# A change to a kernel

A Trainium2 kernel in Tile. Each change is traced through the code before it is run; then its result is given, and at the end why.

## The inputs

From the reference program:

~~~python
D_MODEL = 1024
BATCH = 1
SEQ = 256
DEPTH = 2
N_MIXERS = 2
N_LRU = (DEPTH + 1) // 2
N_FOX = DEPTH // 2
D_RNN = D_MODEL
LRU_BLOCKS = 16
LRU_BLOCK_DIM = D_RNN // LRU_BLOCKS
CONV_WIDTH = 4
LRU_C = 8.0
N_HEADS = 16
HEAD_DIM = D_MODEL // N_HEADS
Q_BLOCK = 128
D_FF = 4 * D_MODEL
EPS = 1e-6
NEG_INF = -1e30
DEPTH_2 = 1
SB_WIDTH = D_MODEL // 2
SB_HEAD_DIM = 64
SB_HEADS = SB_WIDTH // SB_HEAD_DIM
SB_BLOCK = 128
HGRN_WIDTH = D_MODEL // 2
HGRN_HEAD_DIM = 128
HGRN_HEADS = HGRN_WIDTH // HGRN_HEAD_DIM
HGRN_CHUNK = 64
N_EXPERTS = 32
TOP_K = 4
D_FF_2 = D_MODEL
SWIGLU_ALPHA = 1.702
SWIGLU_LIMIT = 7.0
EXPERT_BLOCK = 128
DEEPNORM_ALPHA = (2 * DEPTH_2) ** 0.25
DEEPNORM_BETA = (8 * DEPTH_2) ** -0.25
LN_EPS = 1e-5
RMS_EPS = 1e-6
IN_SPLITS = (SB_WIDTH, SB_WIDTH, SB_WIDTH, HGRN_WIDTH, HGRN_WIDTH, HGRN_WIDTH, HGRN_WIDTH, D_MODEL, D_MODEL)
IN_WIDTH = sum(IN_SPLITS)
_drawn_inputs = setup_inputs
def setup_inputs(seed=0):
    out = dict(first_inputs(seed))
    for name, value in second_inputs(seed + 1).items():
        if name != "x":
            out[name + "_2"] = value
    return out
def setup_inputs(seed=0):
    import zlib
    import numpy as np
    out = dict(_drawn_inputs(seed))
    spreads = {}
    factors = {'mix_norm': 3.349,
     'lru_b_r': 3.881,
     'lru_b_i': 2.952,
     'fox_q_gain': 8.0,
     'fox_k_gain': 7.45,
     'hgrn_lb_logits_2': 28.173,
     'hgrn_norm_g_2': 29.556,
     'router_b_2': 16.643,
     'expert_b_up_2': 26.175,
     'expert_b_down_2': 8.0,
     'ln2_b_2': 2.738}
    for name, (base, spread) in spreads.items():
        noise = np.random.default_rng([zlib.crc32(name.encode()), seed]).standard_normal(out[name].shape)
        drawn = base * np.exp(spread * noise) if base else spread * noise
        out[name] = __import__('jax').numpy.asarray(drawn.astype(out[name].dtype))
    for name, factor in factors.items():
        out[name] = (out[name] * factor).astype(out[name].dtype)
    return out
~~~

## The kernel

This version passes the check below. Parts that the changes do not touch are left out, as marked.

~~~python
from contextlib import ExitStack
import numpy as np
import concourse.bass as bass
import concourse.tile as tile
from concourse import mybir
from concourse._compat import with_exitstack
F32 = mybir.dt.float32
F32R = mybir.dt.float32r
BF = mybir.dt.bfloat16
I32 = mybir.dt.int32
U32 = mybir.dt.uint32
U8 = mybir.dt.uint8
AF = mybir.ActivationFunctionType
OP = mybir.AluOpType
AX = mybir.AxisListType
PSUM = bass.MemoryType.PSUM
ds = bass.ds
D = 1024
KT = 8
S = 256
DFF = 4096
NE = 32
EPS = 1e-6
LN_EPS = 1e-5
ALPHA = 2.0 ** 0.25
NEG = -1e30
LEVELS = [128, 64, 32, 16, 8, 4, 2, 1]
SLOTS = 64
NA, NB = 5, 8
WIDE = {4: 1, 9: 2, 14: 3}
MIX_ORDER = [2048, 1536, 3072, 0, 512, 1024, 3584, 4096, 4608, 2560, 5120]
def rank_of_position():
    rest = iter(range(1 + len(WIDE), NE))
    return [0] + [WIDE[p] if p in WIDE else next(rest) for p in range(1, NE)]
VROWS = {}
def _vrows():
    n = 0
    for name, rows in (("mix_norm", 16), ("conv_w", 32), ("conv_b", 8), ("b_r", 8), ("b_i", 8), ("lam", 8),
                       ("mlp_norm", 16), ("norm_g", 4), ("lb", 8), ("q_gain", 1), ("k_gain", 1),
                       ("ln1_g", 8), ("ln1_b", 8)):
        VROWS[name] = n
        n += rows
    return n
NV = _vrows()
CF = {}
# ... lines 46 to 83 left out
def fused(ctx: ExitStack, tc: tile.TileContext, d, out, dbg=None):
# ... lines 85 to 87 left out
    def dump(name, ap):
        if name in dbg:
            pool.dma_start(dbg[name], ap)
    consts = ctx.enter_context(tc.tile_pool(name="consts", bufs=1))
    xpool = ctx.enter_context(tc.tile_pool(name="xpool", bufs=1))
    ps = ctx.enter_context(tc.tile_pool(name="ps", bufs=4, space=PSUM))
    pa = ctx.enter_context(tc.tile_pool(name="pa", bufs=2, space=PSUM))
    rawA = ctx.enter_context(tc.tile_pool(name="rawA", bufs=NA, side="right"))
    raws = [rawA] * NA
    nraw = [0]
    def raw_tile():
        r = raws[nraw[0] % len(raws)].tile([128, 2048], F32, tag="raw", name="raw")
        nraw[0] += 1
        return r
    def mm(name="mm"):
        return ps.tile([128, 512], F32, tag="mm", name=name)
    def acc(name="acc"):
        return pa.tile([128, 1024], F32, tag="acc", name=name)
    x = xpool.tile([128, 2, D], F32, name="x")
    ident = consts.tile([128, 128], F32, name="ident")
    vrow = consts.tile([16, 128], F32, name="vrow")
    ncf = sum(w for _, w in CF.values())
    cf = consts.tile([128, ncf], F32, name="cf")
    cb = consts.tile([128, 416], BF, name="cb")
    um = consts.tile([128, 8, 128], U8, name="um")
    bf_col = consts.tile([128, 1], F32, name="bf_col")
    V = consts.tile([128, 128], F32, name="V")
    def C(name, rows=128):
        o, w = CF[name]
        return cf[:rows, o:o + w]
    def vc(name, i=0):
        return V[:, VROWS[name] + i:VROWS[name] + i + 1]
    dense = ExitStack()
    dense.enter_context(tc.manual_schedule())
    ones = consts.tile([128, 128], F32, name="ones")
    none = consts.tile([128, 128], F32, name="none")
    act.dma_start(vrow, d["mix_norm"].rearrange("l (k p) -> (l k) p", p=128))
    act.dma_start(ident, d["ident"])
    for c in range(2):
        for t in range(2):
            s = slice(c * 512, (c + 1) * 512)
            sp.dma_start(x[:, t, s], d["x"][0, t * 128:(t + 1) * 128, s])
    pool.memset(ones, 1.0)
    pool.memset(none, -1.0)
    ident_b, fox_bias, sb_bias = cb[:, :128], cb[:, 128:256], cb[:, 256:384]
    vrs = {}
    def vput(part, name, ap, c0=0, eng=pool):
        r0 = VROWS[name] - (16 if part == 0 else 80)
        eng.dma_start(vrs[part][r0:r0 + ap.shape[0], c0:c0 + ap.shape[-1]], ap)
    def load_vectors(part):
        vrs[part] = consts.tile([64, 128], F32, name=f"vr{part}")
        if part == 0:
            vput(0, "conv_w", d["lru_conv_w"][0].rearrange("w (k p) -> (w k) p", p=128))
            vput(0, "conv_b", d["lru_conv_b"][0].rearrange("(k p) -> k p", p=128))
            vput(0, "lam", d["lru_lambda"][0].rearrange("(k p) -> k p", p=128))
            vput(0, "b_r", d["lru_b_r"][0].rearrange("(k a) e -> k (a e)", a=2))
            vput(0, "b_i", d["lru_b_i"][0].rearrange("(k a) e -> k (a e)", a=2))
        else:
            pool.memset(vrs[1], 0.0)
            vput(1, "mlp_norm", d["mlp_norm"].rearrange("l (k p) -> (l k) p", p=128))
            vput(1, "norm_g", d["hgrn_norm_g_2"][0].rearrange("(k p) -> k p", p=128))
            vput(1, "lb", d["hgrn_lb_logits_2"].rearrange("l (k p) -> (l k) p", p=128))
            vput(1, "ln1_g", d["ln1_g_2"][0].rearrange("(k p) -> k p", p=128))
            vput(1, "ln1_b", d["ln1_b_2"][0].rearrange("(k p) -> k p", p=128))
            for r in ("q_gain", "k_gain"):
                for half in range(2):
                    vput(1, r, d["fox_" + r], half * 64)
    def turn_vectors(part):
        rows, c0 = (64, 16) if part == 0 else (48, 80)
        p = mm("pv")
        pe.transpose(p[:, :rows], vrs[part][:rows], ident[:rows, :rows])
        dve.tensor_copy(V[:, c0:c0 + rows], p[:, :rows])
    def small_consts(cp):
        pool.dma_start(bf_col[:16], d["fox_b_f"].rearrange("o h -> h o"))
        pool.dma_start(cf, d["cf"])
        cin = cp.tile([128, 1024], F32, name="cin", tag="sq")
        pool.dma_start(cin[:, :416], d["cb"])
        pool.tensor_copy(cb, cin[:, :416])
        cin2 = cp.tile([128, 1024], F32, name="cin2", tag="sq")
        pool.dma_start(cin2, d["um"].rearrange("p a b -> p (a b)"))
        pool.tensor_copy(um.rearrange("p a b -> p (a b)"), cin2)
    def log_sigmoid(pl, z, rows, n, tag):
        t = [pl.tile([128, n], F32, tag=f"{tag}{i}", name=f"{tag}{i}", bufs=1)[:rows] for i in range(4)]
        act.activation(t[0], z, AF.Abs)
        act.activation(t[0], t[0], AF.Exp, scale=-1.0)
        dve.tensor_scalar_add(t[1], t[0], 2.0)
        dve.reciprocal(t[1], t[1])
        dve.tensor_mul(t[0], t[0], t[1])
        dve.tensor_mul(t[1], t[0], t[0])
        dve.tensor_scalar_mul(t[2], t[1], 1.0 / 15.0)
        for c in (13, 11, 9, 7, 5, 3):
            dve.scalar_tensor_tensor(t[2], t[2], 1.0 / c, t[1], op0=OP.add, op1=OP.mult)
        dve.scalar_tensor_tensor(t[2], t[2], 1.0, t[0], op0=OP.add, op1=OP.mult)
        dve.tensor_scalar_min(t[3], z, 0.0)
        dve.scalar_tensor_tensor(t[3], t[2], -2.0, t[3], op0=OP.mult, op1=OP.add)
        return t[3]
    def rsqrt(pl, v, shape, tag, bufs=2):
        y = pl.tile(shape, F32, tag=tag + "y", name=tag + "y", bufs=bufs)
        t = pl.tile(shape, F32, tag=tag + "t", name=tag + "t", bufs=bufs)
        dve.tensor_scalar(y.bitcast(I32), v.bitcast(I32), -0.5, 1597463007.0, op0=OP.mult, op1=OP.add)
        for _ in range(3):
            dve.tensor_mul(t, v, y)
            dve.scalar_tensor_tensor(t, t, -0.5, y, op0=OP.mult, op1=OP.mult)
            dve.scalar_tensor_tensor(y, t, 1.5, y, op0=OP.add, op1=OP.mult)
        return y
    def split(dst_h, dst_l, src):
        act.copy(dst_h, src)
        dve.tensor_sub(dst_l, src, dst_h.bitcast(F32))
    hpool = dense.enter_context(tc.tile_pool(name="hpool", bufs=1))
    wpool = dense.enter_context(tc.tile_pool(name="wpool", bufs=4))
    npool = dense.enter_context(tc.tile_pool(name="npool", bufs=2))
    plan = []
    raw_of, half_of = {}, {}
    state = {"loaded": 0, "split": 0, "used": 0, "share": False}
    def load_ahead(n):
        while state["loaded"] < min(n, len(plan)):
            i = state["loaded"]
            r = raw_tile()
            ap, k = plan[i]
            rv = r.rearrange("p (k c) -> p k c", k=k)
            if i == 0:
                for j in range(2):
                    sp.dma_start(rv[:, j * k // 2:(j + 1) * k // 2], ap[:, j * k // 2:(j + 1) * k // 2])
            else:
                sp.dma_start(rv, ap)
            raw_of[i] = r
            state["loaded"] += 1
    def split_to(h):
        while state["split"] <= min(h, 2 * len(plan) - 1):
            n = state["split"]
            i, j = divmod(n, 2)
            load_ahead(i + NA)
            wh = wpool.tile([128, 1024], F32R, tag="wh", name="wh")
            wl = wpool.tile([128, 1024], F32R, tag="wl", name="wl")
            src = raw_of[i][:, j * 1024:(j + 1) * 1024]
            act.copy(wh, src)
            (pool if j and state["share"] else dve).tensor_sub(wl, src, wh.bitcast(F32))
            k, c = plan[i][1], 2048 // plan[i][1]
            half_of[n] = [(wh[:, q * c:(q + 1) * c], wl[:, q * c:(q + 1) * c]) for q in range(k // 2)]
            state["split"] += 1
    class Weights:
        def __init__(self, chunks):
            self.at = []
            for ap, k in chunks:
                i = state["used"]
                assert str(plan[i]) == str((ap, k)), (i, plan[i], ap)
                state["used"] += 1
                self.at += [(2 * i + j // (k // 2), j % (k // 2)) for j in range(k)]
        def half(self, k):
            return self.at[k][0]
        def __getitem__(self, k):
            h, j = self.at[k]
            split_to(h + 2)
            return half_of[h][j]
    def cols_of(w, c0):
        return [(w[r:r + 512, c0:c0 + 512].rearrange("(k p) c -> p k c", p=128), 4) for r in range(0, D, 512)]
    def rows_of(w, r0, rows):
        return [(w[r:r + 256, :].rearrange("(k p) c -> p k c", p=128), 2) for r in range(r0, r0 + rows, 256)]
    def quarter_of(w, c0):
        return [(w[:, c0:c0 + 256].rearrange("(k p) c -> p k c", p=128), 8)]
    def branch_of(w, g):
        return [(w[:, g * 512:g * 512 + 512].rearrange("(k p) c -> p k c", p=128), 4)]
    def col_weights(w, c0):
        return Weights(cols_of(w, c0))
    def row_weights(w, r0, rows):
        return Weights(rows_of(w, r0, rows))
    def make_plan():
        w = d["lru_w_in"][0]
        for c0 in (D, D + 512, 0, 512):
            plan.extend(cols_of(w, c0))
        plan.extend(rows_of(d["lru_w_out"][0], 0, D))
        for layer in range(2):
            w1, w2 = d["mlp_w1"][layer], d["mlp_w2"][layer]
            plan.extend(cols_of(w1, 0))
            for g in range(8):
                if g < 7:
                    plan.extend(cols_of(w1, (g + 1) * 512))
                plan.extend(rows_of(w2, g * 512, 512))
            if layer == 0:
                w = d["fox_w_in"][0]
                for g in range(6):
                    if g < 4:
                        for j in range(3):
                            plan.extend(quarter_of(w, j * D + g * 256))
                    if g >= 2:
                        plan.extend(rows_of(d["fox_w_out"][0], 256 * (g - 2), 256))
        for c0 in MIX_ORDER:
            plan.extend(cols_of(d["w_in_2"][0], c0))
        for n in ("w_branch_sb_2", "w_branch_hgrn_2"):
            for g in range(2):
                plan.extend(branch_of(d[n][0], g))
        plan.extend(rows_of(d["w_out_2"][0], 0, D))
    make_plan()
    def three(out_ap, lh, ll, rh, rl, first, last):
        pe.matmul(out_ap, lh, rh, start=first, stop=False, skip_group_check=True)
        pe.matmul(out_ap, lh, rl, start=False, stop=False, skip_group_check=True)
        pe.matmul(out_ap, ll, rh, start=False, stop=last, skip_group_check=True)
    def run_hook(w, k, nk, hooks):
        if hooks and (k == nk - 1 or w.half(k + 1) != w.half(k)):
            i = w.half(k) - w.half(0)
            if i < len(hooks) and hooks[i]:
                hooks[i]()
    def proj_fm(w, hH, hL, nk=KT, hooks=None, banks=None):
        if banks is None:
            p = acc("pf").rearrange("p (a t) -> p a t", a=4)
            banks = [p[:, 0:2], p[:, 2:4]]
        else:
            p = None
        for k in range(nk):
            wh, wl = w[k]
            for f in range(4):
                three(banks[f // 2][:, f % 2, :], wh[:, f * 128:(f + 1) * 128], wl[:, f * 128:(f + 1) * 128],
                      hH[:, k, :], hL[:, k, :], k == 0 and f % 2 == 0, k == nk - 1)
            run_hook(w, k, nk, hooks)
        return p
    def proj_tm(p, w, hH, hL, n, hooks=None):
        for k in range(KT):
            wh, wl = w[k]
            for t in range(2):
                three(p[:, t], hH[:, k, t * 128:(t + 1) * 128], hL[:, k, t * 128:(t + 1) * 128],
                      wh, wl, k == 0 and (t == 0 or n > 256), k == KT - 1)
            run_hook(w, k, KT, hooks)
        return p
    def accum(a, w, aH, aL, steps, first, hooks=None):
        for n, (i, k) in enumerate(steps):
            wh, wl = w[i]
            for t in range(2):
                for c in range(2):
                    s = slice(c * 512, (c + 1) * 512)
                    three(a[t][:, s], aH[:, k, t * 128:(t + 1) * 128], aL[:, k, t * 128:(t + 1) * 128],
                          wh[:, s], wl[:, s], first and n == 0, False)
            run_hook(w, i, 1 << 30, hooks) if n + 1 < len(steps) else None
    def last_blocks(a, w, aH, aL, steps, fresh=False):
        split_to(w.half(steps[-1][0]) + 2)
        def block(t, c):
            s = slice(c * 512, (c + 1) * 512)
            for n, (i, k) in enumerate(steps):
                wh, wl = w[i]
                three(a[t][:, s], aH[:, k, t * 128:(t + 1) * 128], aL[:, k, t * 128:(t + 1) * 128],
                      wh[:, s], wl[:, s], fresh and n == 0, n == len(steps) - 1)
            return a[t][:, s]
        return block
    def turn(block, scale_col):
        hH = hpool.tile([128, KT, S], F32R, tag="hH", name="hH")
        hL = hpool.tile([128, KT, S], F32R, tag="hL", name="hL")
        ss = npool.tile([128, 2, 2], F32, name="ss")
        banks = [mm("pT").rearrange("p (a t) -> p a t", a=2) for _ in range(KT // 2)]
        def m(t, c):
            if block:
                p = block(t, c)
                s = slice(c * 512, (c + 1) * 512)
                return lambda: dve.tensor_add(x[:, t, s], x[:, t, s], p)
            return lambda: None
        def tr(t, c):
            for k in range(4 * c, 4 * c + 4):
                pe.transpose(banks[k // 2][:, k % 2, t * 128:(t + 1) * 128], x[:, t, k * 128:(k + 1) * 128], ident)
        def evac(k2):
            p = banks[k2]
            if scale_col is None:
                act.copy(hH[:, 2 * k2:2 * k2 + 2, :], p)
                dve.tensor_sub(hL[:, 2 * k2:2 * k2 + 2, :], p, hH[:, 2 * k2:2 * k2 + 2, :].bitcast(F32))
            else:
                for a in range(2):
                    k = 2 * k2 + a
                    act.activation(hH[:, k, :], p[:, a, :], AF.Copy, scale=scale_col(k))
                for a in range(2):
                    k = 2 * k2 + a
                    dve.scalar_tensor_tensor(hL[:, k, :], p[:, a, :], scale_col(k), hH[:, k, :].bitcast(F32),
                                             op0=OP.mult, op1=OP.subtract)
        def sq(t, c):
            if scale_col is not None:
                junk = npool.tile([128, 512], F32, name="junk", bufs=1)
                act.activation(junk, x[:, t, c * 512:(c + 1) * 512], AF.Square, accum_out=ss[:, t, c:c + 1])
        m(0, 0)()
        m(1, 0)()
        tr(0, 0)
        add = m(0, 1)
        tr(1, 0)
        add()
        evac(0)
        add = m(1, 1)
        add()
        evac(1)
        tr(0, 1)
        tr(1, 1)
        if not block:
            split_to(0)
        evac(2)
        if not block:
            split_to(1)
        evac(3)
        if not block:
            split_to(2)
        for c in range(2):
            for t in range(2):
                sq(t, c)
        return hH, hL, ss
    def norm_scale(ss):
        v = npool.tile([128, 2], F32, name="v")
        dve.tensor_reduce(v, ss, AX.X, OP.add)
        dve.tensor_scalar(v, v, 1.0 / D, EPS, op0=OP.mult, op1=OP.add)
        r = rsqrt(npool, v, [128, 2], "rs")
        dg = npool.tile([128, 2, 128], F32, name="dg", bufs=1)
        for t in range(2):
            dve.tensor_scalar_mul(dg[:, t], ident, r[:, t:t + 1])
        return r, dg
    def norm_rows(dg):
        p = mm("prb")
        for t in range(2):
            pe.matmul(p[:, t * 128:(t + 1) * 128], ones, dg[:, t], start=(t == 0), stop=True, skip_group_check=True)
        rB = npool.tile([128, S], F32, name="rB")
        act.copy(rB, p[:, :S])
        return rB
    def over(rB, n):
        return rB[:, None, :].to_broadcast([128, n, S])
    p_ = mm("pv")
    pe.transpose(p_[:, :16], vrow[:16], ident[:16, :16])
    dve.tensor_copy(V[:, :16], p_[:, :16])
    load_ahead(NA)
    act.preload_act_table_set("exp_and_others")
    mlp_pool = ExitStack()
    mp = mlp_pool.enter_context(tc.tile_pool(name="mlp", bufs=2, reuse_waits="tile"))
    with tc.tile_pool(name="lru", bufs=1) as lp:
        hH, hL, ss = turn(None, lambda k: vc("mix_norm", k))
        load_vectors(0)
        xb = lp.tile([128, KT, S + 3], F32, name="xb")
        pool.memset(xb[:, :, :3], 0.0)
        wg = {}
        for n in ("r", "i"):
            wg[n] = lp.tile([128, KT, 128], F32, name="wg" + n)
            pool.memset(wg[n], 0.0)
            blocks = d["lru_w_" + n][0].rearrange("(j a) d e -> a d j e", a=2)
            for a in range(2):
                pool.dma_start(wg[n][a * 64:(a + 1) * 64, :, a * 64:(a + 1) * 64], blocks[a])
        load_vectors(1)
        w_in = d["lru_w_in"][0]
        xc = lp.tile([128, KT, S], F32, name="xc")
        rr = lp.tile([128, KT, S], F32, name="rr")
        ii = lp.tile([128, KT, S], F32, name="ii")
        aa = lp.tile([128, KT, S], F32, name="aa")
        gb = lp.tile([128, KT, S], F32, name="gb")
        gt = [lp.tile([128, 4, S], F32, name=f"gt{g}", tag=f"gt{g}") for g in range(2)]
        four = [slice(4 * g, 4 * g + 4) for g in range(2)]
        def conv_first(g):
            for j0 in range(4 * g, 4 * g + 4, 2):
                for j in (j0, j0 + 1):
                    act.activation(xc[:, j], xb[:, j, 0:S], AF.Identity, scale=vc("conv_w", j),
                                   bias=vc("conv_b", j))
                    act.activation(aa[:, j], xb[:, j, 1:1 + S], AF.Copy, scale=vc("conv_w", 8 + j))
                pool.tensor_add(xc[:, j0:j0 + 2], xc[:, j0:j0 + 2], aa[:, j0:j0 + 2])
        def conv(j0):
            for w in range(2, 4):
                for j in (j0, j0 + 1):
                    dve.scalar_tensor_tensor(xc[:, j], xb[:, j, w:w + S], vc("conv_w", 8 * w + j),
                                             xc[:, j], op0=OP.mult, op1=OP.add)
        def gates(g):
            for n, dst in (("r", rr), ("i", ii)):
                for b in range(2):
                    p = mm("pg").rearrange("p (a t) -> p a t", a=2)
                    for a in range(2):
                        j = 4 * g + 2 * b + a
                        pe.matmul(p[:, a, :], wg[n][:, j, :], xc[:, j, :], start=(a == 0), stop=True,
                                  skip_group_check=True)
                    for a in range(2):
                        j = 4 * g + 2 * b + a
                        act.activation(dst[:, j], p[:, a, :], AF.Sigmoid, bias=vc("b_" + n, j))
            pool.tensor_mul(ii[:, four[g]], ii[:, four[g]], xc[:, four[g]])
        def gelu_in(g, p):
            dve.tensor_mul(gb[:, four[g]], p, over(rB, 4))
        def gelu_mid(g):
            s = four[g]
            if g == 0:
                pool.tensor_mul(gt[g], gb[:, s], gb[:, s])
            else:
                act.activation(gt[g], gb[:, s], AF.Square)
            dve.tensor_scalar(gt[g], gt[g], 0.044715, 1.0, op0=OP.mult, op1=OP.add)
            (pool if g == 0 else dve).tensor_mul(gt[g], gt[g], gb[:, s])
        def gelu_out(g):
            act.activation(gt[g], gt[g], AF.Tanh, scale=0.7978845608028654)
            dve.scalar_tensor_tensor(gb[:, four[g]], gt[g], 1.0, gb[:, four[g]], op0=OP.add, op1=OP.mult)
        def decay(g):
            s = four[g]
            for j in range(4 * g, 4 * g + 4):
                act.activation(aa[:, j], rr[:, j], AF.Exp, scale=c8[:, j:j + 1])
            for j in range(4 * g, 4 * g + 4):
                act.activation(rr[:, j], rr[:, j], AF.Tanh, scale=n8[:, j:j + 1])
            act.activation(xc[:, s], aa[:, s], AF.Square)
        def decay_end(g):
            s = four[g]
            dve.scalar_tensor_tensor(rr[:, s], xc[:, s], 1.0, rr[:, s], op0=OP.add, op1=OP.mult)
        def scan(g):
            s = four[g]
            dve.tensor_mul(ii[:, s], ii[:, s], rr[:, s])
            dve.memset(aa[:, s, 0:1], 0.0)
            flat = [q[:, s].rearrange("p j t -> p (j t)") for q in (rr, aa, ii)]
            dve.tensor_tensor_scan(flat[0], flat[1], flat[2], 0.0, op0=OP.mult, op1=OP.add)
        def lru_out(g):
            s = four[g]
            dve.scalar_tensor_tensor(rr[:, s], rr[:, s], 0.5, gb[:, s], op0=OP.mult, op1=OP.mult)
            split(yH[:, s], yL[:, s], rr[:, s])
        lam = V[:, VROWS["lam"]:VROWS["lam"] + 8]
        c8 = lp.tile([128, 8], F32, name="c8")
        n8 = lp.tile([128, 8], F32, name="n8")
        def decay_rates():
            ls = log_sigmoid(lp, lam, 128, 8, "ls")
            dve.tensor_scalar_mul(c8, ls, 8.0)
            dve.tensor_scalar_mul(n8, ls, -8.0)
        rs = []
        def early():
            turn_vectors(0)
            rs.extend(norm_scale(ss))
# ... lines 499 to 509 left out
        yH = lp.tile([128, KT, S], F32R, name="yH", tag="xb")
        yL = lp.tile([128, KT, S], F32R, name="yL")
        gelu_in(0, p)
        decay_end(0)
        def root(g):
            act.activation(rr[:, four[g]], rr[:, four[g]], AF.Sqrt)
# ... lines 516 to 532 left out
    def mlp(layer, h, scale_col, middle=None):
        hH, hL, ss = h
        a = [acc(), acc()]
        NG = DFF // 512
        hid = {}
        def up(g):
# ... lines 539 to 545 left out
            aH = mp.tile([128, 4, S], F32R, name="aH")
            aL = mp.tile([128, 4, S], F32R, name="aL")
            for b in range(2):
                r = mp.tile([128, 2, S], F32, name="r")
                q = mp.tile([128, 2, S], F32, name="q")
# ... lines 551 to 571 left out
    fp = fox_pool.enter_context(tc.tile_pool(name="fox", bufs=2, reuse_waits="tile"))
    w_in = d["fox_w_in"][0]
    wf = fp.tile([128, KT, 128], F32, name="wf", bufs=1)
    wfH = fp.tile([128, KT, 128], F32R, name="wfH", bufs=1)
    wfL = fp.tile([128, KT, 128], F32R, name="wfL", bufs=1)
    qg = fp.tile([128, 1], F32, name="qg", bufs=1)
    qz = [fp.tile([128, 2, 2, S], F32, name=f"qz{g}", bufs=1) for g in range(2)]
    parts = fp.tile([128, S], BF, name="parts", bufs=1)
# ... lines 580 to 585 left out
    def fox_prepare():
        split(wfH, wfL, wf)
        dve.tensor_scalar_mul(qg, vc("q_gain"), 0.125)
# ... lines 589 to 592 left out
    def fox_gate():
        p = mm("pfg")
        for k in range(KT):
            three(p[:, :S], wfH[:, k, :], wfL[:, k, :], hH[:, k, :], hL[:, k, :], k == 0, k == KT - 1)
        return p
    def fox_gate_end(p):
        z = fp.tile([16, S], F32, name="zf", bufs=1)
        dve.tensor_mul(z, p[:16, :S], rB[:16])
        dve.tensor_scalar_add(z, z, bf_col[:16])
        return z
    def fox_decay(z):
        pz = mm("pzT").rearrange("p (t h) -> p t h", h=16)
        for t in range(2):
            pe.transpose(pz[:, t], z[:, t * 128:(t + 1) * 128], ident[:16, :16])
        zt = fp.tile([128, 32], F32, name="zt", bufs=1)
        dve.tensor_copy(zt, pz[:, 0:2].rearrange("p t h -> p (t h)"))
        return log_sigmoid(fp, zt, 128, 32, "lf").rearrange("p (t h) -> p t h", t=2)
    def fox_cumsum(lf):
        pc = mm("pcs")
        pe.matmul(pc[:16, :128], lf[:, 0], C("upto"), start=True, stop=True, skip_group_check=True)
        pe.matmul(pc[:16, 128:256], lf[:, 0], ones, start=False, stop=False, skip_group_check=True)
        pe.matmul(pc[:16, 128:256], lf[:, 1], C("upto"), start=False, stop=True, skip_group_check=True)
        c = fp.tile([16, 2, S], F32, name="c", bufs=1)
        dve.tensor_copy(c[:, 0], pc[:16, :S])
        dve.tensor_copy(parts[0:16], c[:, 0])
        dve.tensor_sub(c[:, 1], c[:, 0], parts[0:16])
        dve.tensor_copy(parts[32:48], c[:, 1])
        z = fp.tile([16, S], F32, name="zf", bufs=1)
        dve.tensor_copy(z, parts[32:48])
        dve.tensor_sub(c[:, 1], c[:, 1], z)
        dve.tensor_copy(parts[64:80], c[:, 1])
    def quarter(c0):
        return Weights(quarter_of(w_in, c0))
    qk, qkn, kT, v, ex, oo = {}, {}, {}, {}, {}, {}
    def fox_qk(g, j, hooks=None):
        if j == 0:
            qk[g] = acc("pqk").rearrange("p (j t c) -> p j t c", j=2, t=2)
        proj_tm(qk[g][:, j], quarter(j * D + g * 256), hH, hL, 256, hooks)
    def head_norm(g):
        p = qk[g].rearrange("p j t c -> p (j t c)")
        sq = fp.tile([128, 16, 64], F32, name="sq")
        ms = fp.tile([128, 16], F32, name="ms")
        pv = p.rearrange("p (n e) -> p n e", e=64)
        act.activation(sq, pv, AF.Square)
        dve.tensor_reduce(ms, sq, AX.X, OP.add)
        mv = ms.rearrange("p (j t h) -> p j t h", j=2, t=2)
        for t in range(2):
            dve.tensor_scalar(mv[:, :, t], mv[:, :, t], r2[:, t:t + 1], EPS, op0=OP.mult, op1=OP.add)
        y = rsqrt(fp, ms, [128, 16], "hr")
        yv = y.rearrange("p (j t h) -> p j t h", j=2, t=2)
        for t in range(2):
            dve.tensor_scalar_mul(yv[:, :, t], yv[:, :, t], r[:, t:t + 1])
        return sq, pv, y
    def head_scale(g, st):
        sq, pv, y = st
        dve.tensor_mul(sq, pv, y[:, :, None].to_broadcast([128, 16, 64]))
        qkn[g] = sq
    def head_turn(g):
        sq = qkn.pop(g)
        kT[g] = fp.tile([128, 2, S], F32, name="kT", bufs=2)
        for j in range(2):
            o = mm("pqT").rearrange("p (a t) -> p a t", a=2)
            for t in range(2):
                for pr in range(2):
                    h = 8 * j + 4 * t + 2 * pr
                    pe.transpose(o[:, pr, t * 128:(t + 1) * 128], sq[:, h:h + 2, :].rearrange("p a e -> p (a e)"),
                                 ident)
            if j == 0:
                for h in range(2):
                    act.activation(qz[g % 2][64 * h:64 * h + 64, :, h, :], o[64 * h:64 * h + 64], AF.Copy,
                                   scale=qg[64 * h:64 * h + 64])
            else:
                dve.tensor_scalar_mul(kT[g], o, vc("k_gain"))
    def fox_v(g, hooks=None):
        o = proj_tm(mm("pv").rearrange("p (t c) -> p t c", t=2), quarter(2 * D + g * 256), hH, hL, 256, hooks)
        v[g] = fp.tile([128, 2, 256], F32, name="v", bufs=2)
        for t in range(2):
            act.activation(v[g][:, t], o[:, t], AF.Copy, scale=r[:, t:t + 1])
    cols = (slice(0, 128), slice(128, 384))
    def scores(g, pr):
        ps_ = acc("pS").rearrange("p (h s) -> p h s", h=2)
        for t in range(2):
            n = 128 * (t + 1)
            for h in range(2):
                hd = 4 * g + 2 * pr + h
                p = ps_[:, h, 128 * t:128 * t + n]
                pe.matmul(p, qz[g % 2][:, pr, h, t * 128:(t + 1) * 128], kT[g][:, pr, :n],
                          start=(t == 0), stop=False, skip_group_check=True)
                pe.matmul(p, cb[:, 384 + hd:385 + hd].to_broadcast([128, 128]), parts[:, :n],
                          start=False, stop=False, skip_group_check=True)
                pe.matmul(p, parts[:, t * 128:(t + 1) * 128],
                          cb[:, 400 + hd:401 + hd].to_broadcast([128, n]),
                          start=False, stop=False, skip_group_check=True)
                pe.matmul(p[:, t * 128:], ident_b, fox_bias, start=False, stop=True, skip_group_check=True)
        nm = fp.tile([128, 2, 2], F32, name="nm")
        sm = fp.tile([128, 2, 2], F32, name="sm")
        e = fp.tile([128, 2, 384], F32, name="e")
        for t in range(2):
            dve.tensor_reduce(nm[:, t], ps_[:, :, cols[t]], AX.X, OP.max, negate=True)
            for h in range(2):
                act.activation(e[:, h, cols[t]], ps_[:, h, cols[t]], AF.Exp, bias=nm[:, t, h:h + 1],
                               accum_out=sm[:, t, h:h + 1])
        ex[g, pr] = (e, sm)
    def softmax(g, pr):
        e, sm = ex[g, pr]
        dve.reciprocal(sm, sm)
        for h in range(2):
            for t in range(2):
                dve.tensor_scalar_mul(e[:, h, cols[t]], e[:, h, cols[t]], sm[:, t, h:h + 1])
    pts = {}
    def turn_weights(g, pr):
        e, _ = ex.pop((g, pr))
        pts[g, pr] = []
        for h in range(2):
            p = mm("pPT").rearrange("p (b t) -> p b t", b=4)
            for b in range(3):
                pe.transpose(p[:, b], e[:, h, b * 128:(b + 1) * 128], ident)
            pt = fp.tile([128, 3, 128], F32, name="pt")
            act.copy(pt, p[:, :3])
            pts[g, pr].append(pt)
    def values(g, pr):
        o = mm("pO")
        pt = pts.pop((g, pr))
        for h in range(2):
            vs = v[g][:, :, (2 * pr + h) * 64:(2 * pr + h) * 64 + 64]
            pe.matmul(o[64 * h:64 * h + 64, :S], vs[:, 0], pt[h][:, 0:2], start=True, stop=False,
                      skip_group_check=True)
            pe.matmul(o[64 * h:64 * h + 64, 128:S], vs[:, 1], pt[h][:, 2], start=False, stop=True,
                      skip_group_check=True)
        if pr == 0:
            oo[g] = (fp.tile([128, 2, S], F32R, name="oH", bufs=2), fp.tile([128, 2, S], F32R, name="oL", bufs=2))
        split(oo[g][0][:, pr], oo[g][1][:, pr], o[:, :S])
    def fox_add(g):
        w = row_weights(d["fox_w_out"][0], 256 * g, 256)
        oH, oL = oo.pop(g)
        def part(t):
            for c in range(2):
                s = slice(c * 512, (c + 1) * 512)
                p = mm("pW")
                for k in range(2):
                    wh, wl = w[k]
                    three(p, oH[:, k, t * 128:(t + 1) * 128], oL[:, k, t * 128:(t + 1) * 128],
                          wh[:, s], wl[:, s], k == 0, k == 1)
                dve.tensor_add(x[:, t, s], x[:, t, s], p)
        return part
    state["share"] = True
    it = {}
    pz = fox_gate()
    def scales():
        it["r"], it["dg"] = norm_scale(ss)
        it["r2"] = fp.tile([128, 2], F32, name="r2", bufs=1)
        dve.tensor_mul(it["r2"], it["r"], it["r"])
        dve.tensor_scalar_mul(it["r2"], it["r2"], 1.0 / 64)
    fox_qk(0, 0, [scales])
    r, r2 = it["r"], it["r2"]
    rB = norm_rows(it["dg"])
    z = fox_gate_end(pz)
    def decays():
        it["lf"] = fox_decay(z)
    fox_qk(0, 1, [decays])
    st = head_norm(0)
    head_scale(0, st)
    fox_v(0, [lambda: fox_cumsum(it["lf"])])
    head_turn(0)
    fox_qk(1, 0)
    for g in range(3):
        scores(g, 0)
        fox_qk(g + 1, 1, [lambda: softmax(g, 0)])
        turn_weights(g, 0)
        scores(g, 1)
        values(g, 0)
        softmax(g, 1)
        st = head_norm(g + 1)
        fox_v(g + 1, [lambda: head_scale(g + 1, st)])
        turn_weights(g, 1)
        if g > 0:
            part = fox_add(g - 1)
            part(0)
            values(g, 1)
            if g == 2:
                head_turn(3)
            part(1)
        if g < 2:
            fox_qk(g + 2, 0, [lambda: (values(0, 1) if g == 0 else None, head_turn(g + 1))])
    scores(3, 0)
    scores(3, 1)
    softmax(3, 0)
    part = fox_add(2)
    part(0)
    turn_weights(3, 0)
    softmax(3, 1)
    values(3, 0)
    part(1)
    turn_weights(3, 1)
    state["share"] = False
    values(3, 1)
    w = row_weights(d["fox_w_out"][0], 768, 256)
    oH, oL = oo.pop(3)
    h = turn(last_blocks([acc(), acc()], w, oH, oL, [(0, 0), (1, 1)], fresh=True), lambda k: vc("mlp_norm", 8 + k))
    dump("x3", x)
    h = mlp(1, h, None)
    dump("x4", x)
    fox_pool.close()
    mlp_pool.close()
    with tc.tile_pool(name="mixo", bufs=1, reuse_waits="tile") as mo_, ExitStack() as attn:
        mp = attn.enter_context(tc.tile_pool(name="mix", bufs=1, reuse_waits="tile"))
        w_in = d["w_in_2"][0]
        xH, xL, _ = h
        oH = [mo_.tile([128, 4, S], F32R, name=f"ooH{i}") for i in range(2)]
        oL = [mo_.tile([128, 4, S], F32R, name=f"ooL{i}") for i in range(2)]
        gates = [mo_.tile([128, KT, S], F32, name=f"gate{i}") for i in range(2)]
        kT = mp.tile([128, 4, S], F32, name="skT")
        sv = mp.tile([128, 2, 512], F32, name="sv")
        hi = mp.tile([128, 2, 512], F32, name="hi")
        qz = mp.tile([128, 4, 2, S], F32, name="sqz")
        pool.memset(qz[64:128, :, 0, :], 0.0)
        pool.memset(qz[0:64, :, 1, :], 0.0)
        restart = mp.tile([128, 4 * S], U8, name="restart")
        pool.memset(restart, 1)
        scT = mp.tile([128, 4, 3, 128], F32, name="scT")
        pool.memset(scT[:, :, 0:2], 0.0)
        lb = mp.tile([128, 4], F32, name="lbt")
        ub = mp.tile([128, 4], F32, name="ubt")
        lt = mp.tile([128, 8], F32, name="lt")
        def fm(c0, hooks=None):
            return proj_fm(col_weights(w_in, c0), xH, xL, hooks=hooks)
        def tmj(c0, hooks=None):
            return proj_tm(acc("pt").rearrange("p (t c) -> p t c", t=2), col_weights(w_in, c0), xH, xL, 512,
                           hooks=hooks)
        def lower_bound():
            l0 = V[:, VROWS["lb"]:VROWS["lb"] + 4]
            l1 = V[:, VROWS["lb"] + 4:VROWS["lb"] + 8]
            dve.tensor_max(ub, l0, l1)
            dve.tensor_sub(lt[:, :4], l0, ub)
            dve.tensor_sub(lt[:, 4:], l1, ub)
            act.activation(lt, lt, AF.Exp)
            dve.tensor_add(ub, lt[:, :4], lt[:, 4:])
            dve.reciprocal(ub, ub)
            dve.tensor_mul(lb, lt[:, :4], ub)
            dve.tensor_scalar(ub, lb, -1.0, 1.0, op0=OP.mult, op1=OP.add)
        hq = mp.tile([128, 4, S], F32, name="hq")
        hk = mp.tile([128, 4, S], F32, name="hk")
        lf = mp.tile([128, 4, S], F32, name="lf")
        sg = mp.tile([128, 4, S], F32, name="sg")
        p = fm(2048, hooks=[lower_bound])
        act.activation(hk, p, AF.Sigmoid)
        for j in range(4):
            dve.tensor_scalar(lf[:, j], hk[:, j], ub[:, j:j + 1], lb[:, j:j + 1], op0=OP.mult, op1=OP.add)
        dve.tensor_scalar(hk, lf, -1.0, 1.0, op0=OP.mult, op1=OP.add)
        p = fm(1536)
        act.activation(sg, p, AF.Sigmoid)
        dve.tensor_mul(hq, p, sg)
        p = fm(3072)
        sg = mp.tile([128, 4, S], F32, name="sg")
        act.activation(sg, p, AF.Sigmoid)
        for j in range(4):
            dve.tensor_scalar_mul(sg[:, j], sg[:, j], vc("norm_g", j))
        act.preload_act_table_set("natural_log_exp_and_others")
        act.activation(lf, lf, AF.Ln)
        zzs = {}
        def halves(ap, m):
            return ap.rearrange("p h (b m) -> p (h b) m", m=m).rearrange("p (n two) m -> p n two m", two=2)
        def prepare(li):
            m = LEVELS[li]
            nb = S // (2 * m)
            zz = mp.tile([128, 4, S], F32, name="zz", bufs=2)
            if m == 1:
                cum = lf
            else:
                cum = mp.tile([128, 4, S], F32, name="cum", bufs=2)
# ... lines 863 to 890 left out
        def diagonal():
            for t in range(2):
                p = mm("pG").rearrange("p (h t) -> p h t", h=4)
                for hd in range(4):
                    pe.matmul(p[:, hd], hk[:, hd, t * 128:(t + 1) * 128], hq[:, hd, t * 128:(t + 1) * 128],
                              start=(hd == 0), stop=True, skip_group_check=True)
                dve.copy_predicated(scT[:, :, t], um[:, 7][:, None, :].to_broadcast([128, 4, 128]), p)
        hs = {}
        def hgrn_out():
            ms = mp.tile([128, 8], F32, name="oms")
            po = [mm("pHO").rearrange("p (h e) -> p h e", h=4) for _ in range(2)]
            for t in range(2):
# ... lines 903 to 912 left out
                osq = mp.tile([128, 4, 128], F32, name="osq", tag="zz", bufs=2)
# ... lines 914 to 916 left out
        def hgrn_norm():
            ms, po = hs["ms"], hs["po"]
            dve.tensor_scalar(ms, ms, 1.0 / 128, EPS, op0=OP.mult, op1=OP.add)
            rr = rsqrt(mp, ms, [128, 8], "om", bufs=1)
            hs["on"] = []
            for t in range(2):
                on = mp.tile([128, 4, 128], F32, name="on", tag="zz", bufs=2)
                dve.tensor_mul(on, po[t], rr[:, 4 * t:4 * t + 4, None].to_broadcast([128, 4, 128]))
                hs["on"].append(on)
        def hgrn_turn():
            for t in range(2):
                p = mm("pHT").rearrange("p (h t) -> p h t", h=4)
                for hd in range(4):
                    pe.transpose(p[:, hd], hs["on"][t][:, hd], ident)
                s = slice(t * 128, (t + 1) * 128)
                dve.tensor_mul(sg[:, :, s], sg[:, :, s], p)
                split(oH[1][:, :, s], oL[1][:, :, s], sg[:, :, s])
        sb = {}
        def sb_logits(pr):
            for h in range(2):
# ... lines 937 to 941 left out
                u = mp.tile([128, 3, 128], F32, name="sbu", bufs=2)
# ... lines 943 to 945 left out
                sf = mp.tile([128, 3, 128], F32, name="sbs", bufs=2)
                dve.scalar_tensor_tensor(sf, z, 0.0, u, op0=OP.max, op1=OP.add)
                pool.tensor_mul(sf[:, 0:2], sf[:, 0:2], C("before")[:, None, :].to_broadcast([128, 2, 128]))
                sb[pr, h] = (p, sf)
        def sb_sums(pr):
            for h in range(2):
                p, sf = sb[pr, h]
                for b in range(3):
                    pe.matmul(p[:, b], C("nge"), sf[:, b], start=False, stop=False, skip_group_check=True)
                pe.matmul(p[:, 2], none, sf[:, 1], start=False, stop=False, skip_group_check=True)
                for b in range(2):
                    pe.matmul(p[:, b], ident_b, sb_bias, start=False, stop=True, skip_group_check=True)
                w = mp.tile([128, 3, 128], F32, name="sbw", tag="sbu", bufs=2)
                act.activation(w, p[:, :3], AF.Exp)
                sb[pr, h] = w
        def sb_values(pr):
            o = mm("pO")
            for h in range(2):
                w = sb.pop((pr, h))
                hd = 2 * pr + h
                vs = sv[:, :, hd * 64:hd * 64 + 64]
                oo = o[64 * h:64 * h + 64]
                pe.matmul(oo[:, 0:128], vs[:, 0], w[:, 0], start=True, stop=False, skip_group_check=True)
                pe.matmul(oo[:, 128:256], vs[:, 0], w[:, 2], start=False, stop=False, skip_group_check=True)
                pe.matmul(oo[:, 128:256], vs[:, 1], w[:, 1], start=False, stop=True, skip_group_check=True)
            split(oH[0][:, pr], oL[0][:, pr], o[:, :S])
# ... lines 972 to 981 left out
            def middle(s=s):
                sb_sums(s)
                level(2 + s)
# ... lines 985 to 1000 left out
        mH = hpool.tile([128, KT, S], F32R, tag="hH", name="mH")
        mL = hpool.tile([128, KT, S], F32R, tag="hL", name="mL")
        def branch(i, g, wn, hooks=None):
            s = slice(4 * g, 4 * g + 4)
            p = proj_fm(Weights(branch_of(d[wn][0], g)), oH[i], oL[i], 4, hooks=hooks)
            dve.tensor_mul(gates[i][:, s], gates[i][:, s], p)
            if i == 1:
                dve.tensor_add(gates[1][:, s], gates[0][:, s], gates[1][:, s])
                split(mH[:, s], mL[:, s], gates[1][:, s])
# ... lines 1010 to 1013 left out
        rawB = ctx.enter_context(tc.tile_pool(name="rawB", bufs=NB, side="right", reuse_waits="tile"))
# ... lines 1015 to 1031 left out
    mo = ctx.enter_context(tc.tile_pool(name="moe", bufs=1))
    ro = ctx.enter_context(tc.tile_pool(name="route", bufs=1))
    h1 = x
    def normalise(wk, src, dst):
        st = wk.tile([128, 2, 6], F32, name="st")
        for h in range(2):
            dve.bn_stats(st[:, h], src[:, h * 512:(h + 1) * 512])
        mv = wk.tile([128, 2], F32, name="mv")
        dve.bn_aggr(mv, st.rearrange("p a b -> p (a b)"))
        v = wk.tile([128, 1], F32, name="lv")
        dve.tensor_scalar_add(v, mv[:, 1:2], LN_EPS)
        r = rsqrt(wk, v, [128, 1], "ln")
        n = wk.tile([128, 1], F32, name="lm")
# ... lines 1045 to 1047 left out
    rw = ro.tile([128, KT, NE], F32, name="rw")
    pool.dma_start(rw, d["router_w_2"][0].rearrange("(k p) e -> p k e", p=128))
    rb = ro.tile([128, NE], F32, name="rb")
    pool.dma_start(rb, d["router_b_2"].to_broadcast([128, NE]))
    bup = mo.tile([128, 2 * D], F32, name="bup")
# ... lines 1053 to 1055 left out
    bdn = ro.tile([128, D], F32, name="bdn")
# ... lines 1057 to 1059 left out
    ob = ro.tile([128, 128], BF, name="ob")
    pool.memset(ob, 1.0)
    before_b = ro.tile([128, 128], BF, name="before_b")
    pool.tensor_copy(before_b, C("before"))
    Q = mo.tile([128, NE], F32, name="Q")
    pool.memset(Q, 0.0)
    RGT = ro.tile([128, 2, S], F32, name="RGT")
# ... lines 1067 to 1070 left out
    h1T = ro.tile([128, KT, S], F32, name="h1T")
# ... lines 1072 to 1081 left out
    lgT = ro.tile([128, S], F32, name="lgT")
# ... lines 1083 to 1086 left out
    lg = ro.tile([128, 2, NE], F32, name="lg")
# ... lines 1088 to 1090 left out
    m8 = ro.tile([128, 2, 8], F32, name="m8")
    i8 = ro.tile([128, 2, 8], U32, name="i8")
    f8 = ro.tile([128, 2, 8], F32, name="f8")
# ... lines 1094 to 1096 left out
    gv = ro.tile([128, 2, 4], F32, name="gv")
    gn = ro.tile([128, 2], F32, name="gn")
    gs = ro.tile([128, 2], F32, name="gs")
# ... lines 1100 to 1103 left out
    oh = ro.tile([128, 2, 4, NE], F32, name="oh")
    og = ro.tile([128, 2, 4, NE], F32, name="og")
# ... lines 1106 to 1108 left out
    M = ro.tile([128, 2, NE], F32, name="M")
    dve.tensor_reduce(M, oh.rearrange("p t j e -> p t e j"), AX.X, OP.add)
    Mb = ro.tile([128, 2, NE], BF, name="Mb")
# ... lines 1112 to 1121 left out
    RG = mo.tile([128, 2, 2, NE], F32, name="RG")
# ... lines 1123 to 1136 left out
    yacc = mo.tile([128, 2, D], F32, name="yacc")
    RP = mo.tile([128, 2, 2, NE], F32, name="RP")
    ids = mo.tile([1, 2, NE], I32, name="ids")
    cnt = mo.tile([32, 1], F32, name="cnt")
    def rank_experts():
        krow = ro.tile([32, NE], F32, name="krow")
        dve.scalar_tensor_tensor(krow, pr[:32, 2], 32.0, C("tie", 32), op0=OP.mult, op1=OP.add)
        dve.memset(krow[:, 0:1], 1e6)
        kcol = ro.tile([32, 1], F32, name="kcol")
# ... lines 1146 to 1148 left out
        rk = ro.tile([32, 1], F32, name="rk")
        tmp32 = ro.tile([32, NE], F32, name="tmp32")
# ... lines 1151 to 1167 left out
    def start_sum():
        for t in range(2):
            for c in range(2):
                s = slice(c * 512, (c + 1) * 512)
                p = mm("pbd")
                pe.matmul(p, RGT[:, 1, t * 128:(t + 1) * 128], bdn[:, s], start=True, stop=True)
                dve.scalar_tensor_tensor(yacc[:, t, s], h1[:, t, s], ALPHA, p, op0=OP.mult, op1=OP.add)
    ov = mo.tile([1, 2 * NE], F32, name="ov")
    ovt = mo.tile([128, 2, 2, 2 * NE], F32, name="ovt")
    ovq = mo.tile([128, 2 * NE], F32, name="ovq")
    cum = ro.tile([1, 2 * NE], F32, name="ovcum")
    eq = ro.tile([1, 16, 2 * NE], BF, name="oveq")
    lst = mo.tile([1, 16], I32, name="ovlst")
    novi = mo.tile([1, 1], I32, name="novi")
    def list_overflow():
# ... lines 1183 to 1197 left out
        lstf = ro.tile([1, 16], F32, name="lstf")
# ... lines 1199 to 1201 left out
    wk = ctx.enter_context(tc.tile_pool(name="moewk", bufs=2))
    def batch(units):
        n = len(units)
        P = wk.tile([128, 2, 4, SLOTS], F32, name="P", bufs=1)
        G = wk.tile([128, 2, 4, SLOTS], F32, name="G", bufs=1)
        for u, (rc, gc, s0) in enumerate(units):
            dve.tensor_tensor(P[:, :, u], C("slots")[:, None, s0:s0 + SLOTS].to_broadcast([128, 2, SLOTS]),
                              rc.to_broadcast([128, 2, SLOTS]), op=OP.is_equal)
            dve.tensor_tensor(G[:, :, u], P[:, :, u], gc.to_broadcast([128, 2, SLOTS]), op=OP.mult)
        xT = wk.tile([128, KT, 4 * SLOTS], F32, name="xT")
# ... lines 1212 to 1219 left out
        GT = wk.tile([128, 2, S], F32, name="GT")
# ... lines 1221 to 1227 left out
    def load_expert(e):
        ups, dns = [], []
        for k in range(KT):
            r = raw_tile()
            sp.dma_start(r, w_up[ds(e, 1), k * 128:(k + 1) * 128, :].rearrange("o p c -> (o p) c"))
            ups.append(r)
        for k in range(4):
            r = raw_tile()
            sp.dma_start(r.rearrange("p (k c) -> p k c", k=2),
                         w_dn[ds(e, 1), k * 256:(k + 1) * 256, :].rearrange("o (k p) c -> p (o k) c", p=128))
            dns += [r[:, 0:1024], r[:, 1024:2048]]
        return ups, dns
    Y2 = {}
    def run_units(units, w, sel, done, ready=False):
# ... lines 1242 to 1260 left out
        for hp in hps:
            hv = hp.rearrange("p (j two) -> p j two", two=2)
            xg = wk.tile([128, 512], F32, name="xg", bufs=1)
            xl = wk.tile([128, 512], F32, name="xl", bufs=1)
            sgm = wk.tile([128, 512], F32, name="sgm", bufs=1)
# ... lines 1266 to 1273 left out
            aT = wk.tile([128, 4, 128], F32, name="aT")
            act.copy(aT, p)
            aTs.append(aT)
        for aT, (bt, u, no) in zip(aTs, units):
# ... lines 1278 to 1284 left out
            if no % 2 == 0 and not ready:
                Y2[0] = wk.tile([128, D], F32, name="y2")
# ... lines 1287 to 1292 left out
    def combine(bt, q, y2):
        GT = bt[1]
        for t in range(2):
            for c in range(2):
                p = mm("pC")
                pe.matmul(p, GT[:, q, t * 128:(t + 1) * 128], y2[:, c * 512:(c + 1) * 512], start=True, stop=True)
                dve.tensor_add(yacc[:, t, c * 512:(c + 1) * 512], yacc[:, t, c * 512:(c + 1) * 512], p)
# ... lines 1300 to 1305 left out
    def get_batch(n):
        i = max(b for b in range(len(firsts)) if firsts[b] <= n)
        if i not in batches and firsts[i] < len(units):
            us = []
            for pos, j in units[firsts[i]:firsts[i + 1]]:
                src = RG if pos == 0 else RP
                us.append((src[:, 0, :, pos:pos + 1], src[:, 1, :, pos:pos + 1], j * SLOTS))
            batches[i] = batch(us)
        return batches.get(i), n - firsts[i]
# ... lines 1315 to 1318 left out
    y0 = wk.tile([128, D], F32, name="y2")
# ... lines 1320 to 1337 left out
    ln2 = wk.tile([128, 2, D], F32, name="xT")
# ... lines 1339 to 1341 left out
    with tc.For_i(0, n_over, 1) as i:
        v = nc.values_load(lst[0:1, ds(i, 1)], engines=[mybir.EngineType.SP, mybir.EngineType.DVE], min_val=0,
                           max_val=2 * NE - 1)
        rc = wk.tile([128, 2, 2, 1], F32, name="rc")
        sc = wk.tile([128, 1], F32, name="sc")
# ... lines 1347 to 1360 left out
_INS = ['x', 'mix_norm', 'mlp_norm', 'mlp_w1', 'mlp_w2', 'lru_w_in', 'lru_conv_w', 'lru_conv_b', 'lru_w_r', 'lru_b_r',
# ... lines 1362 to 1365 left out
def kernel(**inputs):
# ... lines 1367 to 1373 left out
    for name, a in values.items():
        arrays[f"in_{name}_dram"] = a
        args[name] = nc.dram_tensor(f"in_{name}_dram", a.shape, mybir.dt.from_np(a.dtype), kind="ExternalInput").ap()
    out = nc.dram_tensor("out_0_dram", (1, S, D), F32, kind="ExternalOutput").ap()
# ... lines 1378 to 1382 left out
~~~

## The check

Each version is built for the chip and then run in the instruction-level simulator with its race detector on. The run must end, and the outputs must be finite and agree with the reference within bounds. A version can fail by a data race, a semaphore race, a deadlock, NaN or inf, wrong values, a read of memory that it has not written, or a refusal by the build. The simulator fills memory that was never written with NaN and refuses most reads of bytes that still belong to an earlier tile. Tile gives a tile its slot at its first write; tiles of one tag take their slots in the order in which the code first writes them, while other ready work may be reordered; a deadlock over slots is found when the kernel is built.

## Change 1, to the kernel above

~~~diff
--- before.py
+++ after.py
@@ -237,7 +237,7 @@
             return self.at[k][0]
         def __getitem__(self, k):
             h, j = self.at[k]
-            split_to(h + 2)
+            split_to(h + 3)
             return half_of[h][j]
     def cols_of(w, c0):
         return [(w[r:r + 512, c0:c0 + 512].rearrange("(k p) c -> p k c", p=128), 4) for r in range(0, D, 512)]
~~~

### Trace

1. The diff has one hunk. In `Weights.__getitem__`, `split_to(h + 2)` becomes `split_to(h + 3)`. It touches the tags `wh` and `wl` of `wpool` (`bufs=4`, shape [128, 1024], F32R), `state["split"]`, `half_of`, and through `load_ahead(i + NA)` the tag `raw` of `rawA` (`bufs=NA`, 5). No PSUM bank, shape, operand or written semaphore changes.

2. Slot count. Each pass of `split_to` makes one `wh` and one `wl`, written by `act.copy(wh, src)` and `tensor_sub(wl, src, wh.bitcast(F32))`. Tiles of one tag are first written in code order, and here the halves are last read in that order too, so half n needs half n-4 released. After `w[k]` on half h, the old code had written h..h+2, and the fourth slot could still hold h-1. The new code has written h..h+3, so every reader of h-1 must be able to finish before that write.

3. First trips. `turn(None, ...)` runs `split_to(0)`, `(1)`, `(2)`: halves 0 to 2. `cols_of` gives chunks with k=4, so the halves by k are 0,0,1,1,2,2,3,3. The projection calls are left out (lines 499 to 509); the printed `proj_fm` and `proj_tm` both fetch `w[k]` and use it at once. At k=0, `split_to(3)` takes the fourth slot. At k=2, h=1, `split_to(4)` needs half 0, whose matmuls at k=0,1 are already traced. At k=6, h=3, half 6 needs half 2, read at k=4,5. No cycle arises here.

4. Middle and last trips. `quarter_of` has k=8, four steps per half, still ascending, so the rule of step 3 holds. `accum` finishes all four blocks of a step before the next `w[i]`. At the end `min(h, 2 * len(plan) - 1)` stops the lookahead.

5. Raw tiles. `load_ahead(i + NA)` loads chunks up to i+4. Chunk i+4 takes the slot of chunk i-1, whose halves 2i-2 and 2i-1 were split before n=2i. That holds for any lookahead. The tag `raw` closes.

6. Which callers return to an earlier half? `part(t)` in `fox_add` loops `for c`, then `for k in range(2): wh, wl = w[k]`. `rows_of` has k=2, so `k // 2` is 1 and w[0], w[1] are halves H and H+1. All four (t, c) blocks read both. `block` in `last_blocks` has the same form.

7. Numbers for `fox_add(0)`. Plan chunks: lru_w_in 8, lru_w_out 4, MLP layer 0 has 2 + 7×4 + 2 = 32, so fox starts at chunk 44. g=0 takes 44 to 46, g=1 47 to 49, g=2 50 to 52, and the first `fox_w_out` rows are chunk 53: H = 106. The loop agrees: at g=1, `fox_v(2)` uses chunk 52, then `fox_add(0)`. `fox_v(2)` ends on half 105, so the split now stands at 108, with 105 to 108 in the slots.

8. `part(0)`, c=0, k=0: `split_to(109)` needs half 105, fully read. The slots hold 106 to 109. At k=1: `split_to(110)` traces `act.copy` into a new `wh` and needs half 106 released. In the old code this was `split_to(109)`, exactly four live halves. Half 106 still has readers traced later: c=1 of `part(0)` and both blocks of `part(1)`.

9. Can those readers run while the copy waits? The Trainium skill, PSUM — Partial Sum Buffer, states that the ScalarE and VectorE queues are strict FIFO. The dense part runs under `dense.enter_context(tc.manual_schedule())`, read here as keeping the written order on each engine. Between `part(0)` and `part(1)` stands `values(g, 1)`, ending in `split(...)`: `act.copy(dst_h, src)` sits on ScalarE behind the waiting copy of half 110. `part(1)` itself needs oH and oL of group 0, not those of group 1, so the question moves to PSUM.

10. Tag `mm` has 4 slots. After the waiting copy the code takes: pW (t0, c1), pO of `values(1, 1)`, pW (t1, c0), pW (t1, c1), with pW (t0, c0) open. The pW tiles are released by `dve.tensor_add` on VectorE. With `state["share"]` true, half 110 has j=0, so its `tensor_sub` is on VectorE, traced before the first `dve.tensor_add`, and it waits on `wh` 110. Every later add queues behind it. pW (t0,c0), pW (t0,c1), pO and pW (t1,c0) fill the four slots and none is released. pW (t1,c1) gets no bank, so its k=0 matmuls, readers of half 106, never run. Half 106 stays held, half 110 gets no slot: a closed cycle.

11. Remaining places. At g=2, `head_turn(3)` adds two more `mm` tiles before `part(1)`, tightening the same cycle. `last_blocks` after `values(3, 1)` has it too: `w[1]` requests H+4 while block (1,0) and later still read H; `tr(0, 0)` on TensorE needs `dve.tensor_add`, traced after that request, before blocks (0,1) and (1,1). The step lists for the LRU and `mlp` calls are left out, so an earlier instance is not claimed.

12. Weighing. The data split and read are unchanged, and Tile orders each slot reuse, so no race or wrong value is expected. The first fault is a fifth live half in a tag of four slots at `fox_add(0)` at the latest. It rests on written order being kept under `manual_schedule`. The forecast is a deadlock over slots, found at build.

Verdict before the run: it deadlocks (chance of passing: 7 in 100).

### Result

The version deadlocked.

~~~text
DeadlockException: Deadlock detected!
Tile wh_985 (needed by I-987, InstTensorCopy from kernel.py::223) is waiting for a slot of tag 'wh' (without tag= or offset=, a tile's tag is its name) of pool 'wpool' (bufs=4); all of that tag's slots are held by wh_919, wh_935, wh_953, wh_969.
Tile raw_1112 (needed by I-1113, InstDMACopy from kernel.py::212) is waiting for a slot of tag 'raw' (without tag= or offset=, a tile's tag is its name) of pool 'rawA' (bufs=5); all of that tag's slots are held by raw_820, raw_877, raw_917, raw_951, raw_983.
If the tiles on a line above must be live at the same time, raise bufs= for their tag or give some of them another tag.
  line 1378, in kernel: with _tile.TileContext(nc) as tc:
~~~

## Trying a fix

Step 11 describes this form: in `last_blocks`, `w[1]` requests `wh_985` for I-987 while `wh_919`, `wh_935`, `wh_953` and `wh_969` are H to H+3. Re-read pairs must stop at H+3, there and in `fox_add`. A fifth buffer likely exceeds SBUF during the LRU part.

~~~diff
--- before.py
+++ after.py
@@ -240,4 +240,7 @@
             split_to(h + 3)
             return half_of[h][j]
+        def held(self, k):
+            h, j = self.at[k]
+            return half_of[h][j]
     def cols_of(w, c0):
         return [(w[r:r + 512, c0:c0 + 512].rearrange("(k p) c -> p k c", p=128), 4) for r in range(0, D, 512)]
@@ -323,5 +326,5 @@
             s = slice(c * 512, (c + 1) * 512)
             for n, (i, k) in enumerate(steps):
-                wh, wl = w[i]
+                wh, wl = w.held(i)
                 three(a[t][:, s], aH[:, k, t * 128:(t + 1) * 128], aL[:, k, t * 128:(t + 1) * 128],
                       wh[:, s], wl[:, s], fresh and n == 0, n == len(steps) - 1)
@@ -726,4 +729,5 @@
         w = row_weights(d["fox_w_out"][0], 256 * g, 256)
         oH, oL = oo.pop(g)
+        split_to(w.half(1) + 2)
         def part(t):
             for c in range(2):
@@ -731,5 +735,5 @@
                 p = mm("pW")
                 for k in range(2):
-                    wh, wl = w[k]
+                    wh, wl = w.held(k)
                     three(p, oH[:, k, t * 128:(t + 1) * 128], oL[:, k, t * 128:(t + 1) * 128],
                           wh[:, s], wl[:, s], k == 0, k == 1)
~~~

Both callers now split through H+3 once and then read `half_of` without asking for H+4, so four slots hold every live half. All other printed callers ascend and keep `split_to(h + 3)`, where readers of h-1 are already traced. No space is added. The risk is a left-out MLP or LRU caller that returns to an earlier half, or a step list of more than two halves; the original four slots make the latter unlikely. Chance of passing: 87 in 100.

The patched version passed the check.

The run confirms that both callers pass the check with four `wh` slots; nothing was run on a chip. It cures the fault and gives up the longer lookahead in `last_blocks` and `fox_add`, which stop at H+3 as before. The `fox_add` hunks were not tested alone. The try's "`w[1]` requests `wh_985`" takes its index from the printed call after `values(3, 1)`, which comes far later than I-987. The reported call is likely the left-out LRU one. That a fifth buffer exceeds SBUF stayed a guess.

## Why change 1 failed

No such reader may wait, directly or through the queues of the engines, for the copy into the new half. In `turn`, the `tensor_sub` of the new half stands on VectorE before the first `dve.tensor_add`; `tr(0, 0)` waits for that add, and blocks (0,1) and (1,1), which still read H, stand on TensorE behind `tr(0, 0)`. `last_blocks` and `fox_add` fetch the same pair again for each block. Before the change `split_to(h + 2)` on the second half of a pair reached H+3, so H kept its slot until its last block had run.

On a chip. The build stops while the instructions are being ordered, so no program exists and nothing reaches a chip.

The trace in hindsight. Step 6 found the callers that return to an earlier half, and step 11 gave the cycle in `last_blocks`; both hold. The reported instance is earlier than the one counted out in steps 7 to 10: 384 + 96 + 768 + 384 = 1632 matmuls precede the fox weights, more than I-987. It is likely the LRU output projection, with halves 22 to 25 in the slots and 26 requested. The numbers in the names fit: from `wh_969` to `raw_983` there is room for the two tiles and two instructions of half 25, the seven tiles that `turn` makes and the three matmuls of the first step of block (0,0). The `fox_add(0)` cycle was not run separately, though the patched version changes those lines too. Step 5 holds: `raw` appears in the message only downstream of `wh`. Step 3 rested on left-out calls, and step 9 on a reading of `manual_schedule` that the deadlock fits.

To carry over. When a lookahead into a tile tag is raised, count the live tiles against `bufs` at every caller that returns to an earlier tile, not only in the ascending loops. Then check whether the remaining readers of the oldest tile queue behind the instruction that waits for its slot.
